# A change to a kernel

A Trainium2 kernel in raw Bass. Each change is traced through the code before it is run; then its result is given, and at the end why.

## The inputs

From the reference program:

~~~python
D_MODEL = 1024
BATCH = 1
SEQ = 2048
DEPTH = 1
F32 = jnp.float32
EPS = 1e-6
N_MEM = 256
D_MIX = D_MODEL
D_A = D_MIX // 4
D_B = D_MIX // 4
D_C = D_MIX // 4
D_D = D_MIX - D_A - D_B - D_C
HG_HEADS = 4
HG_DK = D_A // HG_HEADS
HG_DV = D_A // HG_HEADS
HG_CHUNK = 64
LRU_BLOCKS = 4
LRU_BW = D_B // LRU_BLOCKS
LRU_CONV = 4
LRU_C = 8.0
S5_GROUP = 16
S5_GROUPS = D_C // S5_GROUP
S5_STATE = 64
RW_HEADS = 4
RW_HD = D_D // RW_HEADS
RW_DECAY_LORA = 32
RW_A_LORA = 32
RW_G_LORA = 64
RW_LN_EPS = 64e-5
P_D = 3 * D_D + RW_DECAY_LORA + RW_A_LORA + RW_G_LORA
XA_HEADS = 4
XA_HD = D_MODEL // XA_HEADS
D_FF = 2816
FFN_CONV = 3
IN_SIZES = (D_A, D_A, D_A, D_A, D_B, D_B, D_C, P_D)
P_IN = sum(IN_SIZES)
IN_SPLITS = tuple(int(v) for v in np.cumsum(IN_SIZES)[:-1])
RW_SPLITS = tuple(int(v) for v in np.cumsum((D_D, D_D, D_D, RW_DECAY_LORA, RW_A_LORA, RW_G_LORA))[:-1])
kernel_name = 'hymba_style_hgrn2_rglru_s5_rwkv7_hybrid'
~~~

## The kernel

This version passes the check below. Parts that the changes do not touch are left out, as marked.

~~~python
from contextlib import ExitStack
import concourse.bass as bass
import numpy as np
from concourse import mybir
F32 = mybir.dt.float32
F32R = mybir.dt.float32r
I32 = mybir.dt.int32
ALU = mybir.AluOpType
ACT = mybir.ActivationFunctionType
AX_X = mybir.AxisListType.X
P = 128
SEQ, D_MODEL, N_MEM = 2048, 1024, 256
# ... lines 13 to 37 left out
    def __init__(self, sem, n=1, unit=1, seed=0):
        self.sem, self.n, self.unit, self.seed = sem, n, unit, seed
    def at(self, p, k=None, back=0):
        k = self.n if k is None else k + 1
        return self.sem, p * (self.n * self.unit) + ((self.seed - back) * self.n + k) * self.unit
    def seed_by(self, engine):
        engine.sem_inc(self.sem, self.seed * self.n * self.unit)
class Own:
    def __init__(self, engine, sem, p=0, n=0):
        self.engine, self.sem, self.p, self.n, self.k = engine, sem, p, n, 0
    def done(self, instruction, signal=None, k=0):
        if signal is None:
            instruction.then_inc(self.sem, 1)
            self.k += 1
            self.engine.wait_ge(self.sem, self.p * self.n + self.k)
        else:
            instruction.then_inc(signal.sem, 1)
            self.engine.wait_ge(*signal.at(self.p, k))
    def check(self):
        assert self.k == self.n, f"{self.k} instructions of its own in a pass, {self.n} were said"
def load_constants(nc, ctx, mixers, D):
    def sb(name, shape, dt=F32):
        return ctx.enter_context(nc.sbuf_tensor(name, shape, dt))
# ... lines 61 to 69 left out
    C = {"prm": prm, "ident": cst[:, 0:P], "headones": cst[:, P:2 * P], "ones": cst[:, 2 * P:3 * P], "reset": cst[:, 3 * P:],
         "pair_mask": masks[:, 0:2 * P].rearrange("p (m n) -> p m n", m=2),
         "level_mask": masks[:, 2 * P:].rearrange("p (m n) -> p m n", n=HD),
         "lora": lora, "lru_w": lru_w, "loaded": sem("constants_loaded"), "loaded_n": 5 * 16,
         "prepared": sem("constants_prepared")}
# ... lines 75 to 84 left out
    own_a, own_v = sem("prep_act_own"), sem("prep_dve_own")
    with nc.Block() as block:
        @block.sync
        def _(sp):
            for dst, src in ((prm[:], D["prm"]), (cst[:], D["cst"]), (masks[:], D["masks"]), (lora[:], D["lora"]),
                             (lru_w[:], D["lru_w"])):
                sp.dma_start(dst, src).then_inc(C["loaded"], 16)
        @block.scalar
        def _(act):
            own = Own(act, own_a)
            act.wait_ge(C["loaded"], C["loaded_n"])
            own.done(act.activation(d[5], cols("lru_lam", G2), ACT.Abs))
            own.done(act.activation(d[5], d[5], ACT.Exp, scale=-1.0))
            own.done(act.activation(d[5], d[5], ACT.Ln, bias=1.0))
        @block.vector
        def _(dve):
            own = Own(dve, own_v)
            dve.wait_ge(C["loaded"], C["loaded_n"])
            own.done(dve.memset(d[7], 0.0))
            own.done(dve.tensor_scalar(d[6], cols("lru_lam", G2), -1.0, 0.0, ALU.mult, ALU.max))
            dve.wait_ge(own_a, 3)
            own.done(dve.tensor_tensor(d[6], d[6], d[5], ALU.add))
            own.done(dve.tensor_scalar(d[0], d[6], -LRU_C, None, ALU.mult))
            own.done(dve.tensor_scalar(d[1], d[6], LRU_C, None, ALU.mult))
            own.done(dve.tensor_tensor(d[3], cols("lb_param", G2), cols("lb_param", G2), ALU.subtract))
            own.done(dve.tensor_scalar(d[3], d[3], 0.0, None, ALU.max))
            own.done(dve.tensor_scalar(d[2], d[3], -1.0, 1.0, ALU.mult, ALU.add))
            own.done(dve.tensor_scalar(d[4], cols("rw_k_a", G2), -1.0, 1.0, ALU.mult, ALU.add))
            dve.memset(d[7], 0.0).then_inc(C["prepared"], 1)
    return C
def project_and_prepare(nc, ctx, D, C):
    with ExitStack() as mem:
        def sb(name, shape, dt=F32):
            return mem.enter_context(nc.sbuf_tensor(name, shape, dt))
        def bank(name, shape):
            return mem.enter_context(nc.psum_tensor(name, shape, F32))
        def sig(name, n=1, unit=1, seed=0):
            return Signal(nc.alloc_semaphore(name), n, unit, seed)
# ... lines 123 to 170 left out
        block = mem.enter_context(nc.Block())
# ... lines 172 to 229 left out
        def _(pool):
            def run(p, has_next):
                for n in range(NF):
                    pool.wait_ge(*w_high_ready.at(p, n))
                    pool.tensor_tensor(w_low[:, n % WR], w_ring[:, n % WR], w_high[:, n % WR], ALU.subtract).then_inc(w_split.sem, 1)
            blocks(nc.gpsimd.Fori, run)
# ... lines 236 to 310 left out
        def _(act):
# ... lines 312 to 328 left out
            def run(p, has_next):
# ... lines 330 to 386 left out
                for t in range(G2):
                    last = act.activation(T["ag"][:, t], T["ag"][:, t], ACT.Ln, bias=1.0, scale=C["lb"][:, t:t + 1])
# ... lines 389 to 421 left out
        def _(dve):
# ... lines 423 to 432 left out
            def scale_block(p):
# ... lines 434 to 436 left out
                for j in range(CB):
                    last = dve.tensor_scalar(x_t[:, j], x_t[:, j], rstd[:, j:j + 1], None, ALU.mult)
# ... lines 439 to 446 left out
            def run(p, has_next):
# ... lines 448 to 457 left out
                for t in range(G2):
                    dve.wait_ge(*proj_out.at(p, 7 + t))
                    xc = T["xc"][:, t]
                    last = LRU_TAPS - 1
# ... lines 462 to 531 left out
                own.done(dve.tensor_scalar(T["inv"][:, 0], aux_v[:], 1.0 / (G2 * P), EPS, ALU.mult, ALU.add), vaux_out, 6)
                dve.wait_ge(*b_root.at(p))
                own.done(dve.reciprocal(T["inv"][:, 0], T["inv"][:, 0]))
# ... lines 535 to 538 left out
            mean_square(0)
# ... lines 540 to 546 stand in the diff
        def bank(name, shape):
            return mem.enter_context(nc.psum_tensor(name, shape, F32))
        def sig(name, n=1, unit=1, seed=0):
            return Signal(nc.alloc_semaphore(name), n, unit, seed)
# ... lines 551 to 595 left out
        loaded = [sig(f"loaded{u}", 2, 16) for u in range(2)]
# ... lines 597 to 610 left out
        rhs_done, rhs_ready, sa_done, sa_ready, ds_done = (sig(n) for n in (
# ... lines 612 to 618 stand in the diff
            return slice(q * HD, (q + 1) * HD)
        def slot(q, t):
            return q * G2 + t
        def head(q, t):
            return slice((t * 2 + q) * HD, (t * 2 + q + 1) * HD)
        def heads(mask, n):
            return mask.broadcast_to([P, H, n])
# ... lines 626 to 630 left out
        def _(sp):
            for s in stored:
                s.seed_by(sp)
            def load(p, u):
                at = bass.ds(p, 1)
                for dst, src in ((feats[u][:], D["scan"][at, :, 0:len(SCAN) - 1]), (cs[u][:, :, 1:], D["scan"][at, :, len(SCAN) - 1])):
                    names = " ".join("bcd"[:len(src.shape) - 2])
                    sp.dma_start(dst, src.rearrange(f"a p {names} -> (a p) {names}")).then_inc(loaded[u].sem, 16)
            def load_v(p, u):
                at = bass.ds(p, 1)
                for dst, src in ((va[u][:], D["va"][at]), (vd[u][:], D["vd"][at])):
                    sp.dma_start(dst, src.rearrange("a p b -> (a p) b")).then_inc(v_loaded[u].sem, 16)
            def run(i, k, u, steps, has_b):
# ... lines 644 to 648 left out
                    load(i + 3, 1 - u)
# ... lines 650 to 657 stand in the diff
        @block.gpsimd
        def _(pool):
# ... lines 660 to 663 left out
            def prepare(p, k, u):
                pool.wait_ge(*loaded[u].at(k))
                q, kk, cum = feats[u][:, Q], feats[u][:, K], feats[u][:, CUM]
                for part in PARTS:
                    for m in part:
# ... lines 669 to 672 left out
                        last = pool.tensor_tensor(x1, c1, middle, ALU.subtract)
                    last.then_inc(exponents.sem, 1)
                for n, part in enumerate(PARTS):
                    pool.wait_ge(*exp_a.at(p, n))
                    for m in part:
# ... lines 678 to 680 left out
                        last = pool.tensor_tensor(x1, x1, q1, ALU.mult)
                last.then_inc(halves_ready.sem, 1)
# ... lines 683 to 692 left out
                    prepare(i + 2, k + 1, u)
# ... lines 694 to 699 stand in the diff
            for s in (cx_out, tok_out, oy_out, diag_out):
                s.seed_by(act)
            def prepare_d(p, u):
                act.wait_ge(*mids.at(p))
                s = small[u]
                for t in range(G2):
                    act.activation(e_from[u][:, t], cs[u][:, t], ACT.Exp, bias=s[:, 0, t:t + 1], scale=DECAY)
                    act.activation(e_to[u][:, t], cs[u][:, t, 1:], ACT.Exp, bias=s[:, 1, t:t + 1], scale=-DECAY)
                act.activation(s[:, 3], s[:, 1], ACT.Exp)
                act.activation(s[:, 4], s[:, 2], ACT.Exp, scale=DECAY).then_inc(exp_d.sem, 1)
            def prepare_a(p, u):
# ... lines 711 to 714 left out
                act.activation(small[u][:, 5], cum[:, :, TC - 1], ACT.Exp).then_inc(exp_qk.sem, 1)
            def exp_halves(p, u, n):
                act.wait_ge(*exponents.at(p, n))
                at = slice(0, 3) if n == 0 else slice(3, NL)
                act.activation(halves[u][:, at], halves[u][:, at], ACT.Exp).then_inc(exp_a.sem, 1)
# ... lines 720 to 724 left out
            def run(i, k, u, steps, has_b):
                n, v = i + 1, 1 - u
                has_a, has_prep = steps > 0, steps > 1
# ... lines 728 to 731 left out
                if has_b:
                    act.wait_ge(*rhs_done.at(i))
                    act.activation(rhs[:].rearrange("p (q t) n -> p q (t n)", q=2), ps_t[:, :, 2 * G2 * HD:3 * G2 * HD], ACT.Copy,
                                   scale=-1.0).then_inc(rhs_ready.sem, 1)
# ... lines 736 to 738 left out
                for level in range(NI - 1):
# ... lines 740 to 743 left out
                    if level == 0 and has_b:
                        act.wait_ge(*scored_a.at(i, 1))
                        for j in range(2):
                            last = act.activation(scores_a[u][rows(j), :, rows(j)], diag_a[rows(j)], ACT.Copy)
# ... lines 748 to 754 left out
                    if level == 2 and has_prep:
                        act.wait_ge(*loaded[u].at(k + 1))
# ... lines 757 to 760 left out
                if has_a:
# ... lines 762 to 764 left out
                    for j in range(2):
                        last = act.activation(inv[v][rows(j), :, rows(j)].rearrange("p (g t) n -> p g t n", g=2),
                                              ps_g[rows(j), :, 2 * P:3 * P].rearrange("p g (t n) -> p g t n", t=G2), ACT.Copy)
                    last.then_inc(inv_out.sem, 1)
# ... lines 769 to 772 left out
                    act.activation(kc_tok[v][:].rearrange("p t n -> p (t n)"), ps_k[:, 1, 0:G2 * TC], ACT.Copy).then_inc(tok_out.sem, 1)
# ... lines 774 to 779 stand in the diff
            exp_halves(0, 0, 1)
# ... lines 781 to 784 left out
        def _(dve):
            start = Own(dve, own["start"])
            dve.wait_ge(C["prepared"], 1)
            zeros = [x[u][:] for u in range(2) for x in (state_a, state_d, scores_a, scores_d, inv)]
            for x in (*zeros, diag_a[:], cs[0][:, :, 0:1], cs[1][:, :, 0:1]):
                last = dve.memset(x, 0.0)
            start.done(last)
            dve.wait_ge(C["loaded"], C["loaded_n"])
# ... lines 793 to 795 left out
            def prepare_mid(p, k, u):
                dve.wait_ge(*loaded[u].at(k))
# ... lines 798 to 844 left out
            def run(i, k, u, steps, has_b):
                n, v = i + 1, 1 - u
                has_a, has_prep = steps > 0, steps > 1
                def multiply(level):
                    for g in range(2):
                        dve.wait_ge(*y_done.at(n, 2 * level + g))
                        dve.tensor_tensor(w[:, g], eye.broadcast_to([P, G2, HD]), ps_g[:, g, 0:P].rearrange("p (t n) -> p t n", t=G2),
                                          ALU.subtract).then_inc(w_ready.sem, 1)
# ... lines 853 to 868 left out
                if has_b and has_a:
                    state_steps(i, u)
                if has_a:
# ... lines 872 to 877 stand in the diff
                    if has_b:
                        dve.wait_ge(*out_done.at(i))
# ... lines 880 to 885 stand in the diff
                    start_inverse(n + 1)
                if has_a:
# ... lines 888 to 890 left out
                    hold(*scored_a.at(n, 0))
# ... lines 892 to 897 stand in the diff
            iterations(run)
        @block.tensor
        def _(pe):
            pe.wait_ge(C["loaded"], C["loaded_n"])
# ... lines 902 to 976 left out
            def right_sides(i, k, u):
# ... lines 978 to 982 left out
                for t in range(G2):
                    for q in range(2):
                        pe.matmul(to(q, t), scores_d[u][:, KPK, slot(q, t)], vd[u][:, head(q, t)], start=t == 0, stop=False,
                                  skip_group_check=True)
# ... lines 987 to 1028 left out
            def run(i, k, u, steps, has_b):
                n, v = i + 1, 1 - u
                has_a, has_prep = steps > 0, steps > 1
# ... lines 1032 to 1084 left out
                if has_prep:
                    first_kinds(n + 1, u)
# ... lines 1087 to 1125 stand in the diff
        gate = sb("gate", [P, G2, SEQ])
        y_sub = u_sub[:].rearrange("p h (t c) -> p h t c", t=L)
        sq = u_g[:].rearrange("p g n -> p (g n)").rearrange("p (t n) -> p t n", t=G2)
# ... lines 1129 to 1137 stand in the diff
        v_done, v_out = sig("v_done", NBANK), sig("v_out", NBANK)
        m_ready, l_done, l_out = sig("m_ready", STEPS), sig("l_done", STEPS * NBANK), sig("l_out", STEPS * NBANK)
        y_done, y_out = sig("y_done5", NBANK), sig("y_out5", NBANK)
        yt_done, yt_out = sig("yt_done", NBANK), sig("yt_out", NBANK)
        glu_done, glu_out = sig("glu_done", NBANK), sig("glu_out", NBANK)
# ... lines 1143 to 1158 stand in the diff
                    sp.dma_start(D["late"][b * CB:(b + 1) * CB, :, len(LATE) - 1, t].rearrange("c p n -> p c n"),
                                 yt[:, t, b * TB:(b + 1) * TB].rearrange("p (c n) -> p c n", c=CB)).then_inc(stored.sem, 16)
# ... lines 1161 to 1174 stand in the diff
            for n in range(4):
                act.wait_ge(*wt_done.at(0, n))
                act.activation(w_in[:, 4 * n:4 * n + 4].rearrange("p g n -> p (g n)"), ps[:, 4 + n], ACT.Copy).then_inc(wt_out.sem, 1)
            for n in range(NBANK):
                act.wait_ge(*v_done.at(0, n))
                act.activation(h[:, 2 * n:2 * n + 2, 1:], ps[:, n].rearrange("p (g n) -> p g n", g=2), ACT.Copy).then_inc(v_out.sem, 1)
            for n in range(NBANK):
                half, g = n // 4, n % 4 * 4
                act.wait_ge(*y_done.at(0, n))
                act.activation(y_sub[:, half, :, g * GC:(g + 4) * GC].rearrange("p t (g c) -> p g t c", g=4),
                               ps[:, n].rearrange("p (g t c) -> p g t c", g=4, t=L), ACT.Gelu_apprx_tanh).then_inc(y_out.sem, 1)
            for n in range(NBANK):
                t, b = n // NB, n % NB
                act.wait_ge(*glu_done.at(0, n))
                act.activation(gate[:, t, b * TB:(b + 1) * TB], ps[:, n], ACT.Sigmoid, bias=col("s5_b_glu", t)).then_inc(glu_out.sem, 1)
# ... lines 1190 to 1196 left out
        @block.vector
# ... lines 1198 to 1260 stand in the diff
                    o_re, o_im = (re[:, L], im[:, L]) if n == 1 else (mr[:, (n - 1) % 2], mi[:, (n - 1) % 2])
                    times(s_re, s_im, o_re, o_im, o_re, o_im)
                c = coef[:, n % 2]
                for half in range(2):
                    r = slice(half * NP, (half + 1) * NP)
                    dve.tensor_copy(c[r, :, half], s_re[r])
                    last = ts(c[r, :, 1 - half], s_im[r], sign[r, 1:2], None, MUL)
                me.done(last)
# ... lines 1269 to 1274 left out
            for n in range(4):
                dve.wait_ge(*t_done.at(0, n))
                for g in range(4 * n, 4 * n + 4):
                    last = stt(taps[:, g], ident, d_skip[:, g:g + 1], ps[:, n, g % 4 * P:(g % 4 + 1) * P], MUL, ADD)
                last.then_inc(t_out.sem, 1)
# ... lines 1280 to 1287 left out
            for n in range(NBANK):
                half, t, j = n // 4, n // 2 % 2, n % 2 * 4
                dve.wait_ge(*yt_done.at(0, n))
                to = yt[:, t].rearrange("p (h s l) -> p h l s", h=2, l=L)[:, half, j:j + 4]
                dve.tensor_copy(to, ps[:, n].rearrange("p (l s) -> p l s", l=4)).then_inc(yt_out.sem, 1)
            for n in range(NBANK):
# ... lines 1294 to 1297 left out
                tt(yt[:, t, at], yt[:, t, at], gate[:, t, at], MUL).then_inc(o_ready.sem, 1)
            for b in range(NB):
                at = slice(b * TB, (b + 1) * TB)
                dve.wait_ge(*n_done.at(0, b))
                ts(inv[:, at], ps[:, b], 1.0 / (G2 * P), EPS, MUL, ADD).then_inc(n_out.sem, 1)
            for b in range(NB):
                at = slice(b * TB, (b + 1) * TB)
                dve.wait_ge(*n_root.at(0, b))
                me.done(dve.reciprocal(inv[:, at], inv[:, at]))
                dve.wait_ge(*sq_ready.at(0, G2 * b + 1))
# ... lines 1308 to 1343 stand in the diff
                    mm = pe.transpose(ps[:, 4 + n, g % 4 * P:(g % 4 + 1) * P], w_p[:, g].rearrange("p s c -> p (s c)"), ident)
                mm.then_inc(wt_done.sem, 1)
            for n in range(NBANK):
# ... lines 1347 to 1349 left out
                for g in (2 * n, 2 * n + 1):
                    mm = pe.matmul(ps[:, n, g % 2 * NS:(g % 2 + 1) * NS], w_in[:, g], u_g[:, g], start=True, stop=True)
# ... lines 1352 to 1362 left out
            for n in range(NBANK):
                half, g0 = n // 4, n % 4 * 4
# ... lines 1365 to 1371 left out
            for n in range(NBANK):
                half, t, j = n // 4, n // 2 % 2, n % 2 * 4
                pe.wait_ge(*y_out.at(0, max(n, 4 * half + 3)))
                for k in range(4):
                    mm = pe.transpose(ps[:, n, k * P:(k + 1) * P], y_sub[:, half, j + k, t * P:(t + 1) * P], ident)
                mm.then_inc(yt_done.sem, 1)
# ... lines 1378 to 1383 stand in the diff
            for b in range(NB):
                pe.wait_ge(*glu_out.at(0, b))
                pe.wait_ge(*sq_ready.at(0, G2 * b + 1))
                for k in range(G2):
                    mm = pe.matmul(ps[:, b], ones, sq[:, k, b * TB:(b + 1) * TB], start=k == 0, stop=k == G2 - 1)
                mm.then_inc(n_done.sem, 1)
PASSES = ((0, 0), (0, 1), (1, 0))
def mix_out(nc, ctx, D, C):
    with ExitStack() as mem:
        def sb(name, shape, dt=F32):
            return mem.enter_context(nc.sbuf_tensor(name, shape, dt))
        def sig(name, n=1, unit=1, seed=0):
            return Signal(nc.alloc_semaphore(name), n, unit, seed)
# ... lines 1397 to 1413 left out
        loaded = [sig(f"m_loaded{u}", 3, 16) for u in range(2)]
# ... lines 1415 to 1417 left out
        S = {n: sig("m_" + n, 1, 1, seed) for n, seed in names.items()}
        h1_stored = sig("h1_stored", 1, 16)
        own_fin, own_pool, sp_hold = (sig("m_own_" + n).sem for n in ("fin", "pool", "hold"))
        block = mem.enter_context(nc.Block())
# ... lines 1422 to 1432 left out
        def _(sp):
# ... lines 1434 to 1468 left out
        def _(pe):
# ... lines 1470 to 1499 left out
        def _(pool):
            def finish(p, u):
                pool.wait_ge(*S["rstd"].at(p))
                o = whole[u][:, 0:G2]
                Own(pool, own_pool, p, 1).done(pool.tensor_tensor(o, oy[u][:, 0], head_var[:, 0], ALU.mult))
                pool.tensor_tensor(o, o, late[u][:, AG], ALU.mult).then_inc(S["o_mixed"].sem, 1)
            def parts(p, i, u, has_before, has_next, has_after):
                if has_next:
                    finish(p + 1, 1 - u)
            tiles(nc.gpsimd.Fori, parts, lambda: finish(0, 0))
        @block.scalar
        def _(act):
# ... lines 1512 to 1597 left out
def attend_memory(nc, ctx, D, C):
    with ExitStack() as mem:
        def sb(name, shape, dt=F32):
            return mem.enter_context(nc.sbuf_tensor(name, shape, dt))
        def sig(name, n=1, unit=1, seed=0):
            return Signal(nc.alloc_semaphore(name), n, unit, seed)
        MT = N_MEM // P
        KVT = 2 * KT
# ... lines 1606 to 1610 left out
        with ExitStack() as pre:
            def psb(name, shape):
                return pre.enter_context(nc.sbuf_tensor(name, shape, F32))
# ... lines 1614 to 1638 left out
                def _(sp):
                    sp.dma_start(m_t[:], D["mem"].rearrange("(j p) n -> p j n", p=P)).then_inc(m_in.sem, 16)
                    for n in range(NT):
                        if n >= NW:
                            sp.wait_ge(*multiplied(n - NW))
                        if n < KVT:
                            src = D["wkv"][n]
                        elif n < KVT + KT:
                            src = D["wq_t"][n - KVT]
                        else:
                            src = D["wo"][n - KVT - KT]
                        sp.dma_start(ring[:, n % NW], src).then_inc(w_in[n % NW].sem, 16)
                @block.scalar
                def _(act):
                    me = Own(act, own_a)
                    act.wait_ge(*m_in.at(0))
                    for j in range(MT):
                        me.done(act.activation(m_junk[:], m_t[:, j], ACT.Square, accum_out=m_sq[:, j:j + 1]),
                                *((m_sumsq,) if j == MT - 1 else ()))
                    act.wait_ge(*m_ms.at(0))
                    me.done(act.activation(m_sq[:], m_sq[:], ACT.Sqrt), m_root)
                    for n in range(KVT):
                        act.wait_ge(*kv_done.at(0, n))
                        act.activation(kv[:, n], ps[:, n % 4, 0:N_MEM], ACT.Copy).then_inc(kv_out.sem, 1)
                    for n in range(4 * XA_HEADS):
                        act.wait_ge(*vw_done.at(0, n))
                        h, j, half = n // 4, n // 2 % 2, n % 2
                        act.activation(val_w[0][:, h * MT + j, half * D_HALF:(half + 1) * D_HALF], ps[:, 4 + n % 4],
                                       ACT.Copy).then_inc(vw_high.sem, 1)
                @block.vector
                def _(dve):
                    me = Own(dve, own_v)
                    dve.wait_ge(*m_sumsq.at(0))
                    me.done(dve.tensor_scalar(m_sq[:], m_sq[:], 1.0 / D_MODEL, EPS, ALU.mult, ALU.add), m_ms)
                    dve.wait_ge(*m_root.at(0))
                    me.done(dve.reciprocal(m_sq[:], m_sq[:]))
                    for j in range(MT):
                        last = dve.tensor_scalar(m_t[:, j], m_t[:, j], m_sq[:, j:j + 1], None, ALU.mult)
                    last.then_inc(m_scaled.sem, 1)
                    for k in range(KT):
                        dve.wait_ge(*m_turned.at(0, k))
                        dve.tensor_scalar(mn[:, k], ps[:, k, 0:N_MEM], col("xa_mem_norm", k), None, ALU.mult)\
                           .then_inc(mn_ready.sem, 1)
                    for n in range(4 * XA_HEADS):
                        dve.wait_ge(*kw_done.at(0, n))
                        h, k = n // 4, n % 4 * 2
                        src, (high, low) = (ps[:, n % 4].rearrange("p (k m) -> p k m", k=2),
                                            (x[:, k:k + 2, h * N_MEM:(h + 1) * N_MEM] for x in key_w))
                        me.done(dve.tensor_copy(high, src))
                        dve.tensor_tensor(low, src, high, ALU.subtract).then_inc(kw_out.sem, 1)
                    for n in range(4 * XA_HEADS):
                        dve.wait_ge(*vw_high.at(0, n))
                        h, j, half = n // 4, n // 2 % 2, n % 2
                        high, low = (x[:, h * MT + j, half * D_HALF:(half + 1) * D_HALF] for x in val_w)
                        dve.tensor_tensor(low, ps[:, 4 + n % 4], high, ALU.subtract).then_inc(vw_out.sem, 1)
# ... lines 1694 to 1750 left out
        ps_h = mem.enter_context(nc.psum_tensor("ps_h", [P, 2, TB], F32))
        ps_m = mem.enter_context(nc.psum_tensor("ps_turned", [P, 2, TB], F32))
        SCALE = XA_HD ** -0.5
# ... lines 1754 to 1757 left out
        S = {n: sig("s3_" + n) for n in names}
        h2_stored, h3_stored = sig("h2_stored", 1, 16), sig("h3_stored", 1, 16, 1)
        own_hn_high = sig("s3_own_hn_high").sem
        own = {n: sig("s3_own_" + n).sem for n in ("dve_soft", "dve_n1", "dve_n2", "dve_hn", "sp_hold")}
        block = mem.enter_context(nc.Block())
# ... lines 1763 to 1818 left out
            def times(ps, lhs, rhs, outs, p, done):
                pe.wait_ge(*S[outs + "0"].at(p))
                for half in range(2):
                    for k in range(KT):
                        if half == 0 and k == KT // 2:
                            pe.wait_ge(*S[outs + "1"].at(p))
                        for a, b in PASSES:
                            mm = pe.matmul(ps[:, half], lhs[a][:, k], rhs[b][:, k, half * TB:(half + 1) * TB],
                                           start=k == a == b == 0, stop=k == KT - 1 and a == 1)
                mm.then_inc(S[done].sem, 1)
# ... lines 1829 to 1956 left out
def gated_mlp(nc, ctx, D, C):
    with ExitStack() as mem:
        def sb(name, shape, dt=F32):
            return mem.enter_context(nc.sbuf_tensor(name, shape, dt))
        def sig(name, n=1, unit=1, seed=0):
            return Signal(nc.alloc_semaphore(name), n, unit, seed)
        DH = D_MODEL // 2
        PAIRS, UNROLL = FF_T // 2, 4
        UP, DOWN, ITEMS = 0, FF_T, 2 * FF_T + 2
        BEFORE_LAST = FF_T - 2
        HN = DOWN + BEFORE_LAST
# ... lines 1968 to 1972 left out
        raw = sb("ffn_raw", [P, 2, 2, 2 + TB])
        tails = sb("tails", [P, FF_T, 2, 2])
        gate, value = sb("ffn_gate", [P, TB]), sb("ffn_value", [P, TB])
# ... lines 1976 to 1980 left out
        ps = mem.enter_context(nc.psum_tensor("ffn_ps", [P, 8, TB], F32))
        loaded = [sig(f"ring_in{u}", ITEMS // 2, 16, 1) for u in range(2)]
# ... lines 1983 to 1993 left out
        block = mem.enter_context(nc.Block())
# ... lines 1995 to 2135 left out
        def _(dve):
# ... lines 2137 to 2148 left out
            def low_hn(p, item):
                for u in range(2):
                    dst, high_part = (x[:, u * KT // 2:(u + 1) * KT // 2].rearrange("p k n -> p (k n)") for x in (hn[1], hn[0]))
                    low(p, item + u, dst, high_part, u)
            def taps(u, g, f, dst, own, signal=None):
                src, at = raw[:, u, g], C["col_at"]
                own.done(dve.tensor_scalar(dst, src[:, 2:2 + TB], at("ffn_conv_w2", f), at("ffn_conv_b", f), ALU.mult, ALU.add))
                own.done(dve.scalar_tensor_tensor(dst, src[:, 1:1 + TB], at("ffn_conv_w1", f), dst, ALU.mult, ALU.add))
                last = dve.scalar_tensor_tensor(dst, src[:, 0:TB], at("ffn_conv_w0", f), dst, ALU.mult, ALU.add)
# ... lines 2158 to 2228 left out
    at, n = {}, 0
    for name, a in parts.items():
        at[name] = n
# ... lines 2232 to 2243 left out
def lay_out(i):
# ... lines 2245 to 2267 left out
    a["s5_d"] = np.tile(i["s5_d"][0].reshape(16, 16).T, (8, 1))
    half = np.arange(P)[:, None] < HD
# ... lines 2270 to 2280 left out
    a["final_gain"] = np.broadcast_to(i["final_norm"], (P, D_MODEL))
    return {n: np.ascontiguousarray(v) for n, v in a.items()}, at
SCRATCH = {"scan": (NCH, P, len(SCAN), G2, TC), "late": (NCH, P, len(LATE), G2, TC), "va": (NCH, P, G2 * P), "cu": (NCH, P, G2 * P),
           "vd": (NCH, P, G2 * P), "oy": (NCH, P, 2, G2, TC), "h1": (SEQ, D_MODEL), "h2": (SEQ, D_MODEL), "h3t": (KT, P, SEQ)}
def build(nc, D):
# ... lines 2286 to 2294 stand in the diff
def kernel(**inputs):
    import concourse.bacc as bacc
    from concourse.bass_utils import run_bass_kernel_spmd
    arrays, prm_at = lay_out({name: np.asarray(a) for name, a in inputs.items()})
    nc = bacc.Bacc("TRN2", target_bir_lowering=False, num_devices=1)
    D = {n: nc.dram_tensor("in_" + n, a.shape, F32, kind="ExternalInput").ap() for n, a in arrays.items()}
    D["prm_at"] = prm_at
    for n, shape in SCRATCH.items():
        D[n] = nc.dram_tensor("scratch_" + n, shape, F32, kind="Internal").ap()
    D["out"] = nc.dram_tensor("out", (SEQ, D_MODEL), F32, kind="ExternalOutput").ap()
# ... lines 2305 to 2307 left out
~~~

## The check

Each version is built for the chip and then run in the instruction-level simulator with its race detector on. The run must end, and the outputs must be finite and agree with the reference within bounds. A version can fail by a data race, a semaphore race, a deadlock, NaN or inf, wrong values, a read of memory that it has not written, or a refusal by the build. The simulator fills memory that was never written with NaN and refuses most reads of bytes that still belong to an earlier tile.

## Change 1, to the kernel above

~~~diff
--- before.py
+++ after.py
@@ -540,7 +540,91 @@
             scale_block(0)
             gained(0)
             blocks(nc.vector.Fori, run)
-def scan_chunks(nc, ctx, D, C):
+S5_GROUPS, S5_STATE, S5_WIDTH = 16, 64, 16
+S5_BLOCK = P // S5_WIDTH
+def s5_buffers(nc, ctx):
+    def sb(name, shape):
+        return ctx.enter_context(nc.sbuf_tensor(name, shape, F32))
+    NG, GC, L = S5_GROUPS, S5_WIDTH, S5_BLOCK
+    S = {n: sb("s5_" + n, shape) for n, shape in (
+        ("raw", [P, 3, NG]), ("sign", [P, 2]), ("b_in", [P, 2, NG, GC]), ("c_in", [P, 2, NG, GC]), ("d_skip", [P, NG]),
+        ("re", [P, L + 1, NG]), ("im", [P, L + 1, NG]), ("sre", [P, L + 1, NG]), ("sim", [P, L + 1, NG]), ("simb", [P, L + 1, NG]),
+        ("b_bar", [P, 2, NG, GC]), ("b_pad", [P, NG, 3, GC]), ("c_pad", [P, NG, 2 * L, GC]), ("w_p", [P, NG, L, GC]),
+        ("tmp", [P, NG, GC]), ("u_sub", [P, 2, L * NG * GC]), ("u_grouped", [P, 2, L * NG * GC]))}
+    S["v"] = [sb(f"s5_v{n}", [P, NG]) for n in range(8)]
+    return S
+def s5_times(dve, me, S5, out_re, out_im, x_re, x_im, y_re, y_im):
+    v = S5["v"]
+    dve.tensor_tensor(v[5][:], x_im, y_im, ALU.mult)
+    dve.tensor_tensor(v[6][:], x_im, y_re, ALU.mult)
+    dve.tensor_tensor(v[7][:], x_re, y_im, ALU.mult)
+    me.done(dve.tensor_tensor(v[4][:], x_re, y_re, ALU.mult))
+    dve.tensor_tensor(out_re, v[4][:], v[5][:], ALU.subtract)
+    me.done(dve.tensor_tensor(out_im, v[6][:], v[7][:], ALU.add))
+def s5_first_powers(dve, me, S5, loaded, dt_done, decay_arg, angle, sines):
+    v, raw, re, im, L = S5["v"], S5["raw"], S5["re"], S5["im"], S5_BLOCK
+    ts, stt, tt = dve.tensor_scalar, dve.scalar_tensor_tensor, dve.tensor_tensor
+    for x in (S5["b_pad"][:], S5["c_pad"][:, :, 0:L - 1], re[:, 0], im[:, 0]):
+        last = dve.memset(x, 0.0)
+    me.done(last)
+    me.done(dve.memset(re[:, 0], 1.0))
+    dve.wait_ge(*loaded.at(0, 1))
+    lr, li = raw[:, 0], raw[:, 1]
+    dve.wait_ge(*dt_done.at(0))
+    me.done(tt(v[1][:], lr, v[0][:], ALU.mult), decay_arg)
+    me.done(tt(v[2][:], li, v[0][:], ALU.mult))
+    me.done(ts(v[5][:], v[2][:], float(1 / (2 * np.pi)), 12582912.0, ALU.mult, ALU.add))
+    me.done(ts(v[5][:], v[5][:], -12582912.0, None, ALU.add))
+    me.done(stt(v[2][:], v[5][:], -6.28125, v[2][:], ALU.mult, ALU.add))
+    me.done(stt(v[2][:], v[5][:], -float(2 * np.pi - 6.28125), v[2][:], ALU.mult, ALU.add))
+    me.done(ts(v[2][:], v[2][:], 3.1415925, -3.1415925, ALU.min, ALU.max), angle)
+    dve.wait_ge(*sines.at(0))
+    me.done(tt(v[4][:], v[4][:], v[4][:], ALU.mult))
+    me.done(ts(v[4][:], v[4][:], -2.0, 1.0, ALU.mult, ALU.add))
+    me.done(tt(re[:, 1], v[4][:], v[1][:], ALU.mult))
+    me.done(tt(im[:, 1], v[3][:], v[1][:], ALU.mult))
+def s5_power(dve, me, S5, n):
+    re, im = S5["re"], S5["im"]
+    s5_times(dve, me, S5, re[:, n + 1], im[:, n + 1], re[:, n], im[:, n], re[:, 1], im[:, 1])
+def s5_gain(dve, me, S5):
+    v, re, im = S5["v"], S5["re"], S5["im"]
+    lr, li = S5["raw"][:, 0], S5["raw"][:, 1]
+    ts, tt = dve.tensor_scalar, dve.tensor_tensor
+    me.done(ts(v[0][:], re[:, 1], -1.0, None, ALU.add))
+    tt(v[1][:], lr, lr, ALU.mult)
+    me.done(tt(v[2][:], li, li, ALU.mult))
+    me.done(tt(v[1][:], v[1][:], v[2][:], ALU.add))
+    me.done(dve.reciprocal(v[1][:], v[1][:]))
+    me.done(ts(v[3][:], li, -1.0, None, ALU.mult))
+    s5_times(dve, me, S5, v[2][:], v[0][:], v[0][:], im[:, 1], lr, v[3][:])
+    me.done(tt(v[2][:], v[2][:], v[1][:], ALU.mult))
+    me.done(tt(v[0][:], v[0][:], v[1][:], ALU.mult))
+    me.done(ts(v[0][:], v[0][:], S5["sign"][:, 0:1], None, ALU.mult))
+def s5_signs(dve, me, S5):
+    ts, sign = dve.tensor_scalar, S5["sign"]
+    ts(S5["sre"][:], S5["re"][:], sign[:, 1:2], None, ALU.mult)
+    ts(S5["simb"][:], S5["im"][:], sign[:, 0:1], None, ALU.mult)
+    me.done(ts(S5["sim"][:], S5["im"][:], -1.0, None, ALU.mult))
+def s5_wide(x):
+    return x.rearrange("p (g c) -> p g c", c=1).broadcast_to([P, S5_GROUPS, S5_WIDTH])
+def s5_input(dve, me, S5, n):
+    tt, v, tmp, b_in, b_bar = dve.tensor_tensor, S5["v"], S5["tmp"], S5["b_in"], S5["b_bar"]
+    me.done(tt(tmp[:], b_in[:, 1 - n], s5_wide(v[0][:]), ALU.mult))
+    me.done(tt(b_bar[:, n], b_in[:, n], s5_wide(v[2][:]), ALU.mult))
+    me.done(tt(b_bar[:, n], b_bar[:, n], tmp[:], ALU.subtract if n else ALU.add))
+    if n == 0:
+        me.done(dve.tensor_copy(S5["b_pad"][:, :, 1], b_bar[:, 0]))
+def s5_output_row(dve, me, S5, n):
+    tt, tmp, c_in, row = dve.tensor_tensor, S5["tmp"], S5["c_in"], S5["c_pad"][:, :, S5_BLOCK - 1 + n]
+    me.done(tt(tmp[:], c_in[:, 1], s5_wide(S5["sim"][:, n]), ALU.mult))
+    me.done(tt(row, c_in[:, 0], s5_wide(S5["sre"][:, n]), ALU.mult))
+    me.done(tt(row, row, tmp[:], ALU.add))
+def s5_input_row(dve, me, S5, n):
+    tt, tmp, b_bar, row = dve.tensor_tensor, S5["tmp"], S5["b_bar"], S5["w_p"][:, :, S5_BLOCK - 1 - n]
+    me.done(tt(tmp[:], b_bar[:, 1], s5_wide(S5["simb"][:, n]), ALU.mult))
+    me.done(tt(row, b_bar[:, 0], s5_wide(S5["re"][:, n]), ALU.mult))
+    me.done(tt(row, row, tmp[:], ALU.add))
+def scan_chunks(nc, ctx, D, C, S5):
     with ExitStack() as mem:
         def sb(name, shape, dt=F32):
             return mem.enter_context(nc.sbuf_tensor(name, shape, dt))
@@ -612,7 +696,9 @@
             "rhs_done", "rhs_ready", "sa_done", "sa_ready", "ds_done"))
         states, out_done, oy_out = sig("states", 1, 1, 2), sig("out_done", 1, 1, 2), sig("oy_out", 1, 1, 2)
         stored = [sig(f"oy_stored{u}", 1, 16, 1) for u in range(2)]
-        own = {n: sig("s2_own_" + n).sem for n in ("dve_a", "dve_b", "start")}
+        own = {n: sig("s2_own_" + n).sem for n in ("dve_a", "dve_b", "start", "s5", "s5_act")}
+        s5_loaded, u_in = sig("s5_loaded", 5, 16), sig("u_in", 1, 16)
+        decay_arg, dt_done, angle, sines = sig("decay_arg"), sig("dt_done"), sig("angle"), sig("sines")
         block = mem.enter_context(nc.Block())
         LAST = NCH - 1
         def rows(q):
@@ -650,8 +736,14 @@
                 if has_b:
                     sp.wait_ge(*oy_out.at(i))
                     sp.dma_start(D["oy"][bass.ds(i, 1)].rearrange("a p k t n -> (a p) k t n"), oy[u][:]).then_inc(stored[u].sem, 16)
+            for name in ("raw", "sign"):
+                sp.dma_start(S5[name][:], D["s5_" + name]).then_inc(s5_loaded.sem, 16)
             for u in range(2):
                 load(u, u)
+            for name, src in (("b_in", "s5_b"), ("c_in", "s5_c"), ("d_skip", "s5_d")):
+                sp.dma_start(S5[name][:], D[src]).then_inc(s5_loaded.sem, 16)
+            src = D["cu"].rearrange("c n x -> (c n x)").rearrange("(h s m) -> s h m", h=2, s=P)
+            sp.dma_start(S5["u_sub"][:], src).then_inc(u_in.sem, 16)
             iterations(run)
             for s in stored:
                 sp.wait_ge(*s.at(NCH // 2 - 1))
@@ -694,6 +786,10 @@
             pool.wait_ge(C["loaded"], C["loaded_n"])
             prepare(0, 0, 0)
             iterations(run)
+            pool.wait_ge(*u_in.at(0))
+            for half in range(2):
+                pool.tensor_copy(S5["u_grouped"][:, half].rearrange("p (g t c) -> p g t c", g=S5_GROUPS, t=S5_BLOCK),
+                                 S5["u_sub"][:, half].rearrange("p (t g c) -> p g t c", g=S5_GROUPS, t=S5_BLOCK))
         @block.scalar
         def _(act):
             act.wait_ge(C["prepared"], 1)
@@ -774,6 +870,14 @@
                     act.wait_ge(*cx_done.at(n))
                     act.activation(inv[v][0:HD, :, HD:].rearrange("p (g t) n -> p g t n", g=2),
                                    ps_g[0:HD, :, P:2 * P].rearrange("p g (t n) -> p g t n", t=G2), ACT.Copy, scale=-1.0).then_inc(cx_out.sem, 1)
+            me, v = Own(act, own["s5_act"]), S5["v"]
+            act.wait_ge(*s5_loaded.at(0, 1))
+            me.done(act.activation(v[0][:], S5["raw"][:, 2], ACT.Exp), dt_done)
+            act.wait_ge(*decay_arg.at(0))
+            me.done(act.activation(v[1][:], v[1][:], ACT.Exp))
+            act.wait_ge(*angle.at(0))
+            me.done(act.activation(v[3][:], v[2][:], ACT.Sin))
+            me.done(act.activation(v[4][:], v[2][:], ACT.Sin, scale=0.5), sines)
             act.wait_ge(*loaded[0].at(0))
             prepare_d(0, 0)
             exp_halves(0, 0, 0)
@@ -872,6 +976,14 @@
                     multiply(2)
                 if has_prep:
                     prepare_mid(i + 2, k + 1, u)
+                if i < 1:
+                    for n in (1, 2, 3) if i < 0 else (6, 7):
+                        s5_power(dve, s5, S5, n)
+                elif i == 1:
+                    s5_signs(dve, s5, S5)
+                    s5_input(dve, s5, S5, 0)
+                elif i < 2 + S5_BLOCK + 1:
+                    s5_output_row(dve, s5, S5, i - 2)
                 if has_a:
                     multiply(3)
                 if has_prep:
@@ -880,6 +992,17 @@
                     prepare_kr(i + 2, u)
                 if has_a:
                     multiply(4)
+                if i < 0:
+                    for n in (4, 5):
+                        s5_power(dve, s5, S5, n)
+                elif i == 0:
+                    s5_gain(dve, s5, S5)
+                elif i == 1:
+                    dve.wait_ge(*s5_loaded.at(0, 4))
+                    s5_input(dve, s5, S5, 1)
+                elif i < 2 + S5_BLOCK:
+                    s5_input_row(dve, s5, S5, i - 2)
+                if has_a:
                     dve.wait_ge(*cy_done.at(n))
                     dve.tensor_copy(corner_y[HD:].rearrange("p (g t) n -> p g (t n)", g=2), ps_g[HD:, :, 0:P]).then_inc(cy_out.sem, 1)
                 if has_prep:
@@ -892,6 +1015,8 @@
                     wait_own(me, pick(me, 3, 0))
                     wait_own(me, pick(me, 4, 1))
                     pick(me, 5, 2).then_inc(scored_a.sem, 1)
+            s5 = Own(dve, own["s5"])
+            s5_first_powers(dve, s5, S5, s5_loaded, dt_done, decay_arg, angle, sines)
             prepare_mid(0, 0, 0)
             prepare_kr(0, 0)
             start_inverse(0)
@@ -1087,39 +1212,26 @@
             triangles(0, 0)
             first_kinds(0, 0)
             iterations(run)
-def state_space(nc, ctx, D, C):
+def state_space(nc, ctx, D, C, S5):
     with ExitStack() as mem:
         def sb(name, shape, dt=F32):
             return mem.enter_context(nc.sbuf_tensor(name, shape, dt))
         def sig(name, n=1, unit=1, seed=0):
             return Signal(nc.alloc_semaphore(name), n, unit, seed)
-        NG, NP, GC = 16, 64, 16
-        L = P // GC
+        NG, NP, GC, L = S5_GROUPS, S5_STATE, S5_WIDTH, S5_BLOCK
         NS = SEQ // L
         HALF = NS // 2
         STEPS = NS.bit_length() - 1
         NBANK = 8
-        raw = sb("s5_raw", [P, 3, NG])
-        b_in, c_in = sb("b_in", [P, 2, NG, GC]), sb("c_in", [P, 2, NG, GC])
-        d_skip = sb("d_skip", [P, NG])
-        sign = sb("sign", [P, 2])
+        d_skip, sign, v, re, im, b_pad, w_p, c_pad, u_sub = (S5[n] for n in (
+            "d_skip", "sign", "v", "re", "im", "b_pad", "w_p", "c_pad", "u_sub"))
         corner = sb("corner", [P, P])
         w_glu = sb("w_glu", [P, G2, G2, P])
-        v = [sb(f"s5_v{n}", [P, NG]) for n in range(8)]
-        re, im = sb("pow_re", [P, L + 1, NG]), sb("pow_im", [P, L + 1, NG])
-        sre, sim = sb("sgn_re", [P, L + 1, NG]), sb("sgn_im", [P, L + 1, NG])
-        simb = sb("sgn_imb", [P, L + 1, NG])
         mr, mi = sb("step_re", [P, 2, NG]), sb("step_im", [P, 2, NG])
         coef = sb("coef", [P, 2, NG, 2])
-        b_bar = sb("b_bar", [P, 2, NG, GC])
-        b_pad = sb("b_pad", [P, NG, 2 * L - 1, GC])
-        w_p = sb("w_p", [P, NG, L, GC])
-        c_pad = sb("c_pad", [P, NG, 2 * L, GC])
-        tmp = sb("s5_tmp", [P, NG, GC])
         w_in = sb("s5_w_in", [P, NG, P])
         taps = sb("taps", [P, NG, P])
         step = [sb(f"step{u}", [P, NG, P]) for u in range(2)]
-        u_sub = sb("u_sub", [P, 2, L * NG * GC])
         u_g = sb("u_g", [P, NG, NS])
         h = sb("s5_h", [P, NG, 1 + NS])
         yt = sb("yt", [P, G2, SEQ])
@@ -1129,9 +1241,7 @@
         inv = sb("s5_inv", [P, SEQ])
         ps = mem.enter_context(nc.psum_tensor("s5_ps", [P, NBANK, TB], F32))
         ident, ones, col = C["ident"], C["ones"], C["col"]
-        loaded, u_in = sig("s5_loaded", 7, 16), sig("u_in", 1, 16)
-        decay_arg, dt_done, root_arg, powers1 = sig("decay_arg"), sig("dt_done"), sig("angle"), sig("sines")
-        weights, c_ready = sig("s5_weights"), sig("c_ready")
+        loaded = sig("s5_late_loaded", 2, 16)
         u_turned, u_out = sig("u_turned", NBANK), sig("u_out", NBANK)
         t_done, t_out = sig("taps_done", 4), sig("taps_out", 4)
         wt_done, wt_out = sig("wt_done", 4), sig("wt_out", 4)
@@ -1143,16 +1253,12 @@
         o_ready, sq_ready = sig("o_ready", NBANK), sig("sq_ready", NBANK)
         n_done, n_out, n_root, yc_ready = sig("n_done", NB), sig("n_out", NB), sig("n_root", NB), sig("yc_ready", NB)
         stored = sig("yc_stored", NB * G2, 16)
-        u_grouped = sig("u_grouped")
-        own_v, own_a = sig("s5_dve_own").sem, sig("s5_act_own").sem
+        own_v = sig("s5_dve_own").sem
         block = mem.enter_context(nc.Block())
         @block.sync
         def _(sp):
-            for dst, src in ((raw, "s5_raw"), (b_in, "s5_b"), (c_in, "s5_c"), (d_skip, "s5_d"), (sign, "s5_sign"),
-                             (corner, "s5_corner"), (w_glu, "s5_glu")):
+            for dst, src in ((corner, "s5_corner"), (w_glu, "s5_glu")):
                 sp.dma_start(dst[:], D[src]).then_inc(loaded.sem, 16)
-            src = D["cu"].rearrange("c n x -> (c n x)").rearrange("(h s m) -> s h m", h=2, s=HALF)
-            sp.dma_start(u_sub[:], src).then_inc(u_in.sem, 16)
             for b in range(NB):
                 sp.wait_ge(*yc_ready.at(0, b))
                 for t in range(G2):
@@ -1161,14 +1267,6 @@
             sp.wait_ge(*stored.at(0))
         @block.scalar
         def _(act):
-            me = Own(act, own_a)
-            act.wait_ge(*loaded.at(0))
-            me.done(act.activation(v[0][:], raw[:, 2], ACT.Exp), dt_done)
-            act.wait_ge(*decay_arg.at(0))
-            me.done(act.activation(v[1][:], v[1][:], ACT.Exp))
-            act.wait_ge(*root_arg.at(0))
-            me.done(act.activation(v[3][:], v[2][:], ACT.Sin))
-            me.done(act.activation(v[4][:], v[2][:], ACT.Sin, scale=0.5), powers1)
             for n in range(NBANK):
                 act.wait_ge(*u_turned.at(0, n))
                 act.activation(u_g[:, 2 * n:2 * n + 2].rearrange("p g n -> p (g n)"), ps[:, n], ACT.Copy).then_inc(u_out.sem, 1)
@@ -1198,63 +1296,11 @@
         def _(dve):
             me = Own(dve, own_v)
             tt, ts, stt = dve.tensor_tensor, dve.tensor_scalar, dve.scalar_tensor_tensor
-            ADD, SUB, MUL = ALU.add, ALU.subtract, ALU.mult
-            for x in (b_pad[:], c_pad[:], h[:, :, 0:1], re[:, 0], im[:, 0]):
-                last = dve.memset(x, 0.0)
-            me.done(last)
-            me.done(dve.memset(re[:, 0], 1.0))
-            dve.wait_ge(*loaded.at(0))
-            lr, li = raw[:, 0], raw[:, 1]
-            dve.wait_ge(*dt_done.at(0))
-            me.done(tt(v[1][:], lr, v[0][:], MUL), decay_arg)
-            me.done(tt(v[2][:], li, v[0][:], MUL))
-            me.done(ts(v[5][:], v[2][:], float(1 / (2 * np.pi)), 12582912.0, MUL, ADD))
-            me.done(ts(v[5][:], v[5][:], -12582912.0, None, ADD))
-            me.done(stt(v[2][:], v[5][:], -6.28125, v[2][:], MUL, ADD))
-            me.done(stt(v[2][:], v[5][:], -float(2 * np.pi - 6.28125), v[2][:], MUL, ADD))
-            me.done(ts(v[2][:], v[2][:], 3.1415925, -3.1415925, ALU.min, ALU.max), root_arg)
-            dve.wait_ge(*powers1.at(0))
-            me.done(tt(v[4][:], v[4][:], v[4][:], MUL))
-            me.done(ts(v[4][:], v[4][:], -2.0, 1.0, MUL, ADD))
-            me.done(tt(re[:, 1], v[4][:], v[1][:], MUL))
-            me.done(tt(im[:, 1], v[3][:], v[1][:], MUL))
-            def times(out_re, out_im, x_re, x_im, y_re, y_im):
-                tt(v[5][:], x_im, y_im, MUL)
-                tt(v[6][:], x_im, y_re, MUL)
-                tt(v[7][:], x_re, y_im, MUL)
-                me.done(tt(v[4][:], x_re, y_re, MUL))
-                tt(out_re, v[4][:], v[5][:], SUB)
-                me.done(tt(out_im, v[6][:], v[7][:], ADD))
-            for n in range(1, L):
-                times(re[:, n + 1], im[:, n + 1], re[:, n], im[:, n], re[:, 1], im[:, 1])
-            me.done(ts(v[0][:], re[:, 1], -1.0, None, ADD))
-            tt(v[1][:], lr, lr, MUL)
-            me.done(tt(v[2][:], li, li, MUL))
-            me.done(tt(v[1][:], v[1][:], v[2][:], ADD))
-            me.done(dve.reciprocal(v[1][:], v[1][:]))
-            me.done(ts(v[3][:], li, -1.0, None, MUL))
-            times(v[2][:], v[0][:], v[0][:], im[:, 1], lr, v[3][:])
-            me.done(tt(v[2][:], v[2][:], v[1][:], MUL))
-            me.done(tt(v[0][:], v[0][:], v[1][:], MUL))
-            me.done(ts(v[0][:], v[0][:], sign[:, 0:1], None, MUL))
-            ts(sre[:], re[:], sign[:, 1:2], None, MUL)
-            ts(simb[:], im[:], sign[:, 0:1], None, MUL)
-            me.done(ts(sim[:], im[:], -1.0, None, MUL))
-            def wide(x):
-                return x.rearrange("p (g c) -> p g c", c=1).broadcast_to([P, NG, GC])
-            for n in range(2):
-                me.done(tt(tmp[:], b_in[:, 1 - n], wide(v[0][:]), MUL))
-                me.done(tt(b_bar[:, n], b_in[:, n], wide(v[2][:]), MUL))
-                me.done(tt(b_bar[:, n], b_bar[:, n], tmp[:], SUB if n else ADD))
-            me.done(dve.tensor_copy(b_pad[:, :, L - 1], b_bar[:, 0]))
-            for n in range(L + 1):
-                me.done(tt(tmp[:], c_in[:, 1], wide(sim[:, n]), MUL))
-                me.done(tt(c_pad[:, :, L - 1 + n], c_in[:, 0], wide(sre[:, n]), MUL))
-                me.done(tt(c_pad[:, :, L - 1 + n], c_pad[:, :, L - 1 + n], tmp[:], ADD), *((c_ready,) if n == L else ()))
-            for n in range(L):
-                me.done(tt(tmp[:], b_bar[:, 1], wide(simb[:, n]), MUL))
-                me.done(tt(w_p[:, :, L - 1 - n], b_bar[:, 0], wide(re[:, n]), MUL))
-                me.done(tt(w_p[:, :, L - 1 - n], w_p[:, :, L - 1 - n], tmp[:], ADD), *((weights,) if n == L - 1 else ()))
+            ADD, MUL = ALU.add, ALU.mult
+            dve.memset(h[:, :, 0:1], 0.0)
+            dve.wait_ge(*loaded.at(0, 0))
+            def times(*args):
+                s5_times(dve, me, S5, *args)
             def make_step(n):
                 s_re, s_im = (re[:, L], im[:, L]) if n == 0 else (mr[:, n % 2], mi[:, n % 2])
                 if n:
@@ -1308,36 +1354,26 @@
                 for t in range(G2):
                     last = stt(yt[:, t, at], yt[:, t, at], col("s5_norm", t), inv[:, at], MUL, MUL)
                 last.then_inc(yc_ready.sem, 1)
-        @block.gpsimd
-        def _(pool):
-            pool.wait_ge(*u_in.at(0))
-            for half in range(2):
-                last = pool.tensor_copy(gate[:, half].rearrange("p (g t c) -> p g t c", g=NG, t=L),
-                                        u_sub[:, half].rearrange("p (t g c) -> p g t c", g=NG, t=L))
-            last.then_inc(u_grouped.sem, 1)
         @block.tensor
         def _(pe):
             pe.wait_ge(C["loaded"], C["loaded_n"])
-            pe.wait_ge(*u_grouped.at(0))
-            u4 = gate[:].rearrange("p h (g m) -> p h g m", g=NG)
+            u4 = S5["u_grouped"][:].rearrange("p h (g m) -> p h g m", g=NG)
             for n in range(NBANK):
                 for g in (2 * n, 2 * n + 1):
                     for half in range(2):
                         at = (g % 2 * 2 + half) * P
                         mm = pe.transpose(ps[:, n, at:at + P], u4[:, half, g], ident)
                 mm.then_inc(u_turned.sem, 1)
-            pe.wait_ge(*loaded.at(0))
-            pe.wait_ge(*c_ready.at(0))
             for n in range(4):
                 pe.wait_ge(*u_out.at(0, n))
                 for g in range(4 * n, 4 * n + 4):
                     for s in range(L):
-                        mm = pe.matmul(ps[:, n, g % 4 * P:(g % 4 + 1) * P],
-                                       b_pad[:, g, L - 1 - s:2 * L - 1 - s].rearrange("p s c -> p (s c)"),
+                        strip = slice(s // 2 * 2 * GC, (s // 2 + 1) * 2 * GC)
+                        mm = pe.matmul(ps[strip, n, g % 4 * P:(g % 4 + 1) * P],
+                                       b_pad[:, g, 1 - s % 2:3 - s % 2].rearrange("p s c -> p (s c)"),
                                        c_pad[:, g, L - 1 - s:2 * L - 1 - s].rearrange("p s c -> p (s c)"),
-                                       start=s == 0, stop=s == L - 1)
+                                       start=s % 2 == 0, stop=s % 2 == 1, skip_group_check=True)
                 mm.then_inc(t_done.sem, 1)
-            pe.wait_ge(*weights.at(0))
             for n in range(4):
                 pe.wait_ge(*u_out.at(0, 4 + n))
                 for g in range(4 * n, 4 * n + 4):
@@ -1378,6 +1414,7 @@
             for n in range(NBANK):
                 t, b = n // NB, n % NB
                 pe.wait_ge(*yt_out.at(0))
+                pe.wait_ge(*loaded.at(0))
                 for k in range(G2):
                     mm = pe.matmul(ps[:, n], w_glu[:, k, t], yt[:, k, b * TB:(b + 1) * TB], start=k == 0, stop=k == G2 - 1)
                 mm.then_inc(glu_done.sem, 1)
@@ -2286,9 +2323,13 @@
     with ExitStack() as ctx:
         with ExitStack() as mixers:
             C = load_constants(nc, ctx, mixers, D)
-            for stage in (project_and_prepare, scan_chunks, state_space):
-                with nc.cleanup_on_exit():
-                    stage(nc, ctx, D, C)
+            with nc.cleanup_on_exit():
+                project_and_prepare(nc, ctx, D, C)
+            with ExitStack() as s5:
+                S5 = s5_buffers(nc, s5)
+                for stage in (scan_chunks, state_space):
+                    with nc.cleanup_on_exit():
+                        stage(nc, ctx, D, C, S5)
         for stage in (mix_out, attend_memory, gated_mlp):
             with nc.cleanup_on_exit():
                 stage(nc, ctx, D, C)
~~~

### Trace

1. The hunks in order.
 - The first adds `s5_buffers` and its helpers (`s5_first_powers`, `s5_power`, `s5_gain`, `s5_input`, the row functions). `b_pad` shrinks to 3 blocks and `u_grouped` is new.
 - The scan semaphores gain `s5_loaded` (5 increments of 16), `u_in`, `decay_arg`, `dt_done`, `angle`, `sines` and two own semaphores.
 - SP gains `raw` and `sign`, then `load(0,0)` and `load(1,1)`, then `b_in`, `c_in`, `d_skip` and `u_sub`.
 - Pool gains two copies after its iterations. ACT gains four activations before `prepare_d(0, 0)`.
 - DVE gains `s5_first_powers` before `prepare_mid`, and two slots of work per iteration.
 - `state_space` loses its own buffers, preparation, Pool block and three PE waits. It gets `s5_late_loaded` (2 by 16), and the tap matmuls move to 32-partition strips.
 - `build` wraps the scan and `state_space` in one stack that holds S5.

2. New names on DVE. `s5` is assigned before `iterations(run)` is called, so the closure finds it. `iterations(run)` takes no `Fori`, unlike `blocks(nc.gpsimd.Fori, run)`. Its body is left out; `if has_a`, `i + 1` and the slot arguments fit Python integers. The comparisons `i < 1` and `elif i == 1` rest on that.

3. Power schedule. At i = -1 the first slot makes n = 1, 2, 3 (powers 2, 3, 4) and the second makes n = 4, 5 (powers 5, 6). At i = 0, n = 6, 7 give powers 7 and 8, then `s5_gain` runs. At i = 1 come the signs and `s5_input` 0, then `s5_input` 1. Output rows run i = 2..10, n = 0..8. Input rows run i = 2..9, n = 0..7. Every row of `c_pad` (0..6 zeroed, 7..15 written) and of `w_p` (7 down to 0) is filled. Coverage is complete.

4. Does splitting `if has_a:` around `multiply(4)` lose anything? The `cy_done` wait and the copy stand again under `if has_a:`. Nothing is lost.

5. Do ACT and DVE deadlock in the prelude? ACT waits `s5_loaded`, then signals `dt_done`. DVE waits `dt_done` and signals `decay_arg` after `v[1]`. ACT applies Exp in place and waits `angle`. DVE gives `angle` after the clamp and waits `sines`. `sines` is attached to the last Sin, and ACT has waited for the earlier two on its own semaphore or in queue order. `prepare_d` waits `mids`, which comes after all this on DVE. There is no cycle.

6. What do the DMA waits count? For `Signal.at(0, 1)` with n = 5, unit = 16, seed = 0, k becomes 2, and the value is (0 + 2) * 16 = 32. So both `act.wait_ge(*s5_loaded.at(0, 1))` and `dve.wait_ge(*loaded.at(0, 1))` ask for 32. The author means `raw` and `sign`. The question is whether only those two can make 32.

7. SP issues `raw` (+16), `sign` (+16), then `load(0,0)` and `load(1,1)`. The printed body of `load` holds two `dma_start` calls and no wait. Then `b_in`, `c_in` and `d_skip` each add 16 to the same `s5_loaded.sem`. No wait stands between them, so all five can be in flight. The DMA page of the Trainium skill says that completion is not FIFO per issuing engine. It also says that when two DMAs in flight share a semaphore, a partial count can be filled by the later one's engines. For example, `sign` 16 plus `b_in` 16 make 32 while `raw` has not landed. ACT then reads `S5["raw"][:, 2]` and DVE reads `lr, li` too early. The load DMAs in between narrow the chance and order nothing. The wait can be met by different increments, so the suspicion stands.

8. Is `b_in` covered for its first read? At i = 1 the first slot runs `s5_input(dve, s5, S5, 0)`, which reads `b_in[:, 1]` and `b_in[:, 0]`. The only wait for all five loads, `dve.wait_ge(*s5_loaded.at(0, 4))` (value 80), stands in the second slot, in front of `s5_input` 1. Before i = 1 DVE has waited only for 32. Waits on later `loaded[u]` values concern other DMAs on that queue, and by the same page those say nothing about an earlier DMA's writes on engines that they do not use. On `s5_loaded` alone this DMA write is not ordered before the DVE read. `c_in` is first read at i = 2, after the 80, and is covered.

9. In `state_space`, `loaded` has n = 2, and `dve.wait_ge(*loaded.at(0, 0))` asks for 16. `corner` and `w_glu` are issued back to back on that semaphore, so `w_glu`'s engines can fill part of the 16 meant for `corner`. This is the fault of step 7 again. PE's `loaded.at(0)` asks for 32, the full count, and is sound for `w_glu`.

10. The tap strips. For s even, blocks 1 and 2 of `b_pad` are (b, 0), and for s odd blocks 0 and 1 are (0, b). Strip s // 2 spans 32 partitions, starting at 0, 32, 64 or 96. The two matmuls place b at block s, as the former seven-zero padding did. Flags: `start` at even s clears the bank in that quadrant only. Earlier groups g in the bank have stopped there and add nothing more, so the cleared bits are harmless. M = 32 at a quadrant start is a legal column tile. The values agree.

11. `b_pad` is zeroed whole, and block 1 is filled by `s5_input` 0. The removed PE waits `c_ready`, `weights` and `u_grouped` rest on work now done in the earlier stage, which is left under `nc.cleanup_on_exit()`. Its body is not printed, but stages already hand DRAM scratch over that way. Pool waits `u_in.at(0)` = 16, a single DMA, before copying, and that is sound.

12. `h[:, :, 0:1]` is cleared without an increment. DVE work with increments follows in the same strict FIFO queue, before `m_ready`. ACT writes columns 1 onward, which are disjoint bytes.

13. Space. S5 takes about 16 + 16 + 16 + 8 KiB for the large buffers plus some 14 KiB of small ones. The scan's own buffers are left out, so the total cannot be formed.

14. Weighing. Steps 7 and 9 give partial waits on a semaphore that several DMAs in flight raise. Step 8 gives a read of `b_in` ahead of the wait for its full count on `s5_loaded`. The wait for 32 in the scan's prelude is met well before i = 1, and its ambiguity is in the program whatever the timing. The forecast is a semaphore race on `s5_loaded`, with a `b_in` data race as the next candidate.

Verdict before the run: it fails with a semaphore race (chance of passing: 6 in 100).

### Result

The version failed with a semaphore race.

~~~text
SemaphoreRace: Activation (I-4322) waits for semaphore $155 s5_loaded >= 32, which can be met by SP (I-3553) (incremented it to 16), SP (I-3554) (incremented it to 32) and also by SP (I-3554) (incremented it to 32), SP (I-3559) (incremented it to 48): on hardware the wait may pass after either.
~~~

## Trying a fix

Step 7 found this: ACT's wait for 32 on `s5_loaded`, meant for I-3553 and I-3554, can count I-3559, which is likely `b_in`. The first pair needs its own semaphore. The same patch puts the wait for `b_in` ahead of its first read (step 8) and mends the partial wait on `s5_late_loaded` (step 9).

~~~diff
--- before.py
+++ after.py
@@ -698,5 +698,5 @@
         stored = [sig(f"oy_stored{u}", 1, 16, 1) for u in range(2)]
         own = {n: sig("s2_own_" + n).sem for n in ("dve_a", "dve_b", "start", "s5", "s5_act")}
-        s5_loaded, u_in = sig("s5_loaded", 5, 16), sig("u_in", 1, 16)
+        s5_first, s5_loaded, u_in = sig("s5_first", 2, 16), sig("s5_loaded", 3, 16), sig("u_in", 1, 16)
         decay_arg, dt_done, angle, sines = sig("decay_arg"), sig("dt_done"), sig("angle"), sig("sines")
         block = mem.enter_context(nc.Block())
@@ -738,5 +738,5 @@
                     sp.dma_start(D["oy"][bass.ds(i, 1)].rearrange("a p k t n -> (a p) k t n"), oy[u][:]).then_inc(stored[u].sem, 16)
             for name in ("raw", "sign"):
-                sp.dma_start(S5[name][:], D["s5_" + name]).then_inc(s5_loaded.sem, 16)
+                sp.dma_start(S5[name][:], D["s5_" + name]).then_inc(s5_first.sem, 16)
             for u in range(2):
                 load(u, u)
@@ -872,5 +872,5 @@
                                    ps_g[0:HD, :, P:2 * P].rearrange("p g (t n) -> p g t n", t=G2), ACT.Copy, scale=-1.0).then_inc(cx_out.sem, 1)
             me, v = Own(act, own["s5_act"]), S5["v"]
-            act.wait_ge(*s5_loaded.at(0, 1))
+            act.wait_ge(*s5_first.at(0))
             me.done(act.activation(v[0][:], S5["raw"][:, 2], ACT.Exp), dt_done)
             act.wait_ge(*decay_arg.at(0))
@@ -982,4 +982,5 @@
                 elif i == 1:
                     s5_signs(dve, s5, S5)
+                    dve.wait_ge(*s5_loaded.at(0))
                     s5_input(dve, s5, S5, 0)
                 elif i < 2 + S5_BLOCK + 1:
@@ -999,5 +1000,4 @@
                     s5_gain(dve, s5, S5)
                 elif i == 1:
-                    dve.wait_ge(*s5_loaded.at(0, 4))
                     s5_input(dve, s5, S5, 1)
                 elif i < 2 + S5_BLOCK:
@@ -1017,5 +1017,5 @@
                     pick(me, 5, 2).then_inc(scored_a.sem, 1)
             s5 = Own(dve, own["s5"])
-            s5_first_powers(dve, s5, S5, s5_loaded, dt_done, decay_arg, angle, sines)
+            s5_first_powers(dve, s5, S5, s5_first, dt_done, decay_arg, angle, sines)
             prepare_mid(0, 0, 0)
             prepare_kr(0, 0)
@@ -1299,5 +1299,5 @@
             ADD, MUL = ALU.add, ALU.mult
             dve.memset(h[:, :, 0:1], 0.0)
-            dve.wait_ge(*loaded.at(0, 0))
+            dve.wait_ge(*loaded.at(0))
             def times(*args):
                 s5_times(dve, me, S5, *args)
~~~

Every wait on these loads now asks for the full count: 32 on `s5_first`, 48 on `s5_loaded` and 32 on `s5_late_loaded`. The helper's `at(0, 1)` equals 32 when n is 2. SP issues these DMAs before its iterations, so the waits close no cycle. One more semaphore is used. The main risk is a second fault in the moved preparation or the strips, which the first stop hid. Chance of passing: 80 in 100.

The patched version deadlocked.

~~~text
DeadlockException: Deadlock detected!
simulate(): machine quiescent with 58 timeline(s) still parked — deadlock:
  core 0 I-3573: parked on SemWait { wait: SyncWait { sync_type: semaphore, id: 138, ant_name: Some("raw_used"), wait_mode: sem_ge_imm, wait_value: Some(2), wait_reg: None }, receive_overhead_ns: 0 }
  core 0 I-3759: parked on SemWait { wait: SyncWait { sync_type: semaphore, id: 117, ant_name: Some("low_out"), wait_mode: sem_ge_imm, wait_value: Some(2), wait_reg: None }, receive_overhead_ns: 8 }
  core 0 I-4380: parked on SemWait { wait: SyncWait { sync_type: semaphore, id: 127, ant_name: Some("x_done"), wait_mode: sem_ge_imm, wait_value: Some(7), wait_reg: None }, receive_overhead_ns: 8 }
  core 0 I-4382: parked on DeviceAcquire { device: Engine { engine: Activation, component: WAIT_STAGE }, role: OTHER, parts: DeviceParts { mask: 65535, mode: 0 } }
[cut]
~~~

### A second try, on top of the first

The first fault is gone: no race on `s5_loaded` is reported, and a deadlock that it hid now shows. ACT's I-4380 wants `x_done` 7, SP's I-3573 `raw_used` 2, and I-3759, likely Pool's, `low_out` 2; the message is cut before any DVE line. DVE's `run` sets `n = i + 1`, and `multiply` closes over that name. At i = -1 the change's `for n in (1, 2, 3)` leaves n at 3 instead of 0. `multiply(3)` then waits for `y_done.at(3, 6)`, a count of chunk 3, while PE still needs `w_ready` for chunk 0, likely before that `x_done`. The loop over `(4, 5)` spoils `multiply(4)`'s successor `cy_done.at(n)` and `start_inverse(n + 1)` alike. Both loops need a name of their own.

~~~diff
--- before.py
+++ after.py
@@ -978,6 +978,6 @@
                     prepare_mid(i + 2, k + 1, u)
                 if i < 1:
-                    for n in (1, 2, 3) if i < 0 else (6, 7):
-                        s5_power(dve, s5, S5, n)
+                    for power in (1, 2, 3) if i < 0 else (6, 7):
+                        s5_power(dve, s5, S5, power)
                 elif i == 1:
                     s5_signs(dve, s5, S5)
@@ -995,6 +995,6 @@
                     multiply(4)
                 if i < 0:
-                    for n in (4, 5):
-                        s5_power(dve, s5, S5, n)
+                    for power in (4, 5):
+                        s5_power(dve, s5, S5, power)
                 elif i == 0:
                     s5_gain(dve, s5, S5)
~~~

With `n` kept at `i + 1`, `multiply(3)`, `multiply(4)`, the `cy_done` wait and `start_inverse(n + 1)` again name the chunk in hand, as in the passing kernel. The powers are still 2 to 8, since only the loop name changes. The added DVE work otherwise waits only on its own semaphore and on finished loads. What remains unproved is `state_space`, which no run has reached: the strips and the dropped waits. Chance of passing: 85 in 100.

The patched version passed the check.

The pass confirms that both faults, the race and the deadlock behind it, are gone; the patched version was not run on a chip. The patch cures both and keeps the moved preparation. At i = 1 DVE now waits for all three tables ahead of `s5_input` 0, and in `state_space` it waits for `w_glu` as well as `corner`. No run tested those two hunks alone. The second try's sentence that the added DVE work otherwise waits only on its own semaphore and on finished loads is false: `s5_first_powers` also waits for ACT's `dt_done` and `sines`. The way from DVE's wrong wait to the waits in the deadlock message runs through lines that are left out; the pass after the rename bears out the cause, not each link.

## Why change 1 failed

The rule that decides the race stands in the message and in the Trainium skill's DMA page: completion is not FIFO per issuing engine, and DMAs in flight on one semaphore can fill a partial count. The kernel before the change waited for the full count of the semaphore that its seven table loads shared, 7 * 16 = 112. By that page a chip could read stale bytes too.

The second fault rests on a rule of Python: a closure reads the enclosing function's variable as it stands at the call. Before the change the powers were made in `state_space`, by `for n in range(1, L)`, outside any function whose `n` named a chunk.

The trace in hindsight. The forecast was right. Steps 6 and 7 decided it: the value 32, and `sign` plus `b_in` without `raw`, the pair that the message likely shows.

Step 4, "Nothing is lost", is false. The wait and the copy do stand again, but the new loops in front of them rebind the `n` that `cy_done.at(n)` and `multiply` read. The first try kept both loops and deadlocked, and renaming their variable alone turned that into a pass. Steps 2, 3 and 14 miss it. The first try's forecast names the moved preparation, where the fault lay, but not the loop variable.

Step 8's read of `b_in` ahead of the wait for its full count on `s5_loaded` is gone in the patched version, with `s5_loaded.at(0)`, now 48, ahead of `s5_input` 0. So is step 9's partial wait, now `loaded.at(0)`, 32. No run reported either of the two. Steps 2, 11 and 13 lean on left-out lines.

To carry over. When preparation is moved between stages, check that each wait on a semaphore shared by several DMAs asks for the full count of all of them, unless every DMA that it leaves out is ordered after the wait or after the completion of those that it counts. When loops are put inside an existing function, check that their variable does not rebind a name that later lines or closures read.
